# A change to a kernel

A Trainium2 kernel in Tile. Each change is traced through the code before it is run; then its result is given, and at the end why.

## The inputs

From the reference program:

~~~python
D_MODEL = 1024
BATCH = 1
SEQ = 512
DEPTH = 2
CTX_LEN = 256
GRID_W = 64
N_EVEN = (DEPTH + 1) // 2
N_ODD = DEPTH // 2
EPS = 1e-6
MLA_HEADS = 8
QK_NOPE = 64
QK_ROPE = 32
QK_HEAD = QK_NOPE + QK_ROPE
V_HEAD = 64
Q_LORA = 384
KV_LORA = 256
ROPE_BASE = 10000.0
Q_BLOCK = 128
FNET_GROUPS = 4
FNET_GROUP_W = 128
FNET_W = FNET_GROUPS * FNET_GROUP_W
CONF_GROUPS = 4
CONF_W = 512
CONF_WIDTH = 31
SC_W = 512
SC_WIDTH = 3
D_FF = -(-8 * D_MODEL // (3 * 256)) * 256
EVEN_KV_END = Q_LORA + KV_LORA + QK_ROPE
EVEN_IN = EVEN_KV_END + FNET_W
EVEN_MIX = MLA_HEADS * V_HEAD + FNET_W
ODD_IN = 2 * CONF_W + 3 * SC_W
ODD_MIX = CONF_W + SC_W
kernel_name = 'hybrid_mla_fnet_conformer_shortconv_dit'
_drawn_inputs = setup_inputs
def setup_inputs(seed: int = 0) -> dict:
    key = jax.random.key(seed)
    keys = iter(jax.random.split(key, 40))
    def normal(shape, scale):
        return jax.random.normal(next(keys), shape, jnp.float32) * scale
    def gain(shape):
        return 1.0 + 0.05 * jax.random.normal(next(keys), shape, jnp.float32)
    E, O, L, D = N_EVEN, N_ODD, DEPTH, D_MODEL
    return {
        'x': normal((BATCH, SEQ, D), 1.0),
        'c': normal((BATCH, D), 1.0),
        'ctx': normal((BATCH, CTX_LEN, D), 1.0),
        'c_ctx': normal((D,), 1.0),
        'ada_w': normal((L, D, 6 * D), 0.5 * D ** -0.5),
        'ada_b': normal((L, 6 * D), 0.02),
        'norm1_g': gain((L, D)),
        'norm2_g': gain((L, D)),
        'ffn_w1': normal((L, D, D_FF), D ** -0.5),
        'ffn_w3': normal((L, D, D_FF), D ** -0.5),
        'ffn_w2': normal((L, D_FF, D), D_FF ** -0.5),
        'a_w_in': normal((E, D, EVEN_IN), D ** -0.5),
        'a_q_ln_g': gain((E, Q_LORA)),
        'a_kv_ln_g': gain((E, KV_LORA)),
        'a_w_uq': normal((E, Q_LORA, MLA_HEADS, QK_HEAD), Q_LORA ** -0.5),
        'a_w_uk': normal((E, KV_LORA, MLA_HEADS, QK_NOPE), KV_LORA ** -0.5),
        'a_w_uv': normal((E, KV_LORA, MLA_HEADS, V_HEAD), KV_LORA ** -0.5),
        'a_q_norm_g': gain((E, QK_HEAD)),
        'a_k_norm_g': gain((E, QK_HEAD)),
        'a_w_out': normal((E, EVEN_MIX, D), EVEN_MIX ** -0.5),
        'b_w_in': normal((O, D, ODD_IN), D ** -0.5),
        'b_conf_dw': normal((O, CONF_WIDTH, CONF_W), CONF_WIDTH ** -0.5),
        'b_conf_dw_b': normal((O, CONF_W), 0.02),
        'b_conf_ln_g': gain((O, CONF_W)),
        'b_conf_ln_b': normal((O, CONF_W), 0.02),
        'b_sc_dw': normal((O, SC_WIDTH, SC_W), SC_WIDTH ** -0.5),
        'b_w_out': normal((O, ODD_MIX, D), ODD_MIX ** -0.5),
    }
def setup_inputs(seed=0):
    import zlib
    import numpy as np
    out = dict(_drawn_inputs(seed))
    spreads = {}
    factors = {'ctx': 7.054,
     'c_ctx': 2.785,
     'a_q_ln_g': 8.0,
     'a_kv_ln_g': 8.0,
     'a_w_uq': 3.09,
     'a_w_uk': 3.393,
     'a_q_norm_g': 8.0,
     'a_k_norm_g': 8.0,
     'b_conf_dw_b': 8.0,
     'b_conf_ln_g': 49.45,
     'b_conf_ln_b': 122.67,
     'norm2_g': 5.574}
    for name, (base, spread) in spreads.items():
        noise = np.random.default_rng([zlib.crc32(name.encode()), seed]).standard_normal(out[name].shape)
        drawn = base * np.exp(spread * noise) if base else spread * noise
        out[name] = jnp.asarray(drawn.astype(out[name].dtype))
    for name, factor in factors.items():
        out[name] = (out[name] * factor).astype(out[name].dtype)
    return out
~~~

## The kernel

This version passes the check below. Parts that the changes do not touch are left out, as marked.

~~~python
from contextlib import ExitStack
import numpy as np
import concourse.bass as bass
import concourse.tile as tile
from concourse import mybir
from concourse._compat import with_exitstack
F32 = mybir.dt.float32
F32R = mybir.dt.float32r
BF16 = mybir.dt.bfloat16
AF = mybir.ActivationFunctionType
ALU = mybir.AluOpType
AX = mybir.AxisListType
PSUM = bass.MemoryType.PSUM
P = 128
D = 1024
KT = 8
S = 512
HS = 256
CT = 256
NK = CT + S
NH = 8
DH = 96
# ... lines 23 to 42 stand in the diff
    ("ada_b", 96), ("norm1", 16), ("norm2", 16), ("qln", 3), ("kvln", 2), ("qg", 1), ("kg", 1),
    ("dw", 124), ("dwb", 4), ("lng", 4), ("lnb", 4), ("scdw", 12),
):
    _VEC[_n] = (_off, _w)
    _off += _w
NVEC = _off
@with_exitstack
# ... lines 50 to 56 stand in the diff
    const = ctx.enter_context(tc.tile_pool(name="const", bufs=1))
    units = ctx.enter_context(tc.tile_pool(name="units", bufs=3))
    big = ctx.enter_context(tc.tile_pool(name="big", bufs=1))
    tmp = ctx.enter_context(tc.tile_pool(name="tmp", bufs=4))
    sm = ctx.enter_context(tc.tile_pool(name="sm", bufs=4))
    pp = ctx.enter_context(tc.tile_pool(name="pp", bufs=8, space=PSUM))
    uid = [0]
    def nm(base):
        uid[0] += 1
        return f"{base}_{uid[0]}"
    def ps(shape=(P, S)):
        return pp.tile([P, S], F32, tag="ps", name=nm("ps"))
    def t2k(n=S):
        return tmp.tile([P, n], F32, tag="t", bufs=TB, name=nm("t"))
    def slot(i, shape, dt=F32):
        return big.tile(shape, dt, tag=f"S{i}", name=nm(f"s{i}"))
    def f32(ap):
        return ap.bitcast(F32)
# ... lines 75 to 84 stand in the diff
    def raw_unit(src, n):
        raw = units.tile([P, D], F32, tag="wraw", bufs=RB, name=nm("wraw"))
        nc.sync.dma_start(raw[:, :n], src)
        return raw
    def mm3(o, wh, wl, ah, al, start, stop):
        T.matmul(o, wh, ah, start=start, stop=False)
        T.matmul(o, wh, al, start=False, stop=False)
        T.matmul(o, wl, ah, start=False, stop=stop)
    ones = const.tile([P, P], F32, name="ones")
    V.memset(ones, 1.0)
    sel = const.tile([P, 2], F32, name="sel")
    V.memset(sel, 0.0)
# ... lines 97 to 100 left out
    scb = const.tile([P, D], F32, name="scb")
    crow = units.tile([P, D], F32, tag="ada", bufs=AB, name="crow")
    nc.sync.dma_start(crow[0:1, :], cc[0:1, :])
    A.activation(crow[0:1, :], crow[0:1, :], AF.Silu)
    X = [const.tile([P, S], F32, name=f"x{k}") for k in range(KT)]
    for k in range(KT):
        nc.sync.dma_start(X[k], xT[k])
# ... lines 108 to 114 left out
    def rsqrt_small(dst, src, n):
        G.tensor_tensor(dst, src, nhalf.to_broadcast([P, n]), ALU.pow)
    def ada_tile(dst, idx, src, scv, raw=None, pin=False):
        if raw is None:
            raw = units.tile([P, D], F32, tag="ada", bufs=AB, name=nm("ada"))
            nc.sync.dma_start(raw, src)
        i = V.tensor_tensor_reduce(raw, raw, scv, 1.0, vc("ada_b", idx), ALU.mult, ALU.add, accum_out=dst)
# ... lines 122 to 124 left out
        if c % 2 and (c < 16 or 24 <= c < 40):
            g = vc("norm1", l * 8 + c // 2) if c < 16 else vc("norm2", l * 8 + (c - 24) // 2)
            A.activation(dst, dst, AF.Identity, scale=g, bias=g)
    mods = {}
    def ada_jobs(l, key, base, n, pin=True):
        m = const.tile([P, n], F32, name=f"m_{l}_{key}")
        mods[l, key] = m
        return [lambda j=j: ada_tile(m[:, j:j + 1], l * 48 + base + j, ada[l * 48 + base + j], scb, pin=pin)
                for j in range(n)]
    def shift_col(m):
        return lambda k: m[:, 2 * k:2 * k + 1]
    def scale_col(m):
        return lambda k: m[:, 2 * k + 1:2 * k + 2]
    bg = []
    def pump(n):
        for _ in range(min(n, len(bg))):
            bg.pop(0)()
    def rstd_1(stat_mms, n, count):
        nt = n // P
        st = ps()
        for t in range(nt):
            stat_mms(st[:, 2 * t:2 * t + 2], t)
        ms = sm.tile([P, 4], F32, tag="ms", name=nm("ms"))
        V.tensor_scalar(ms[:, :nt], st[:, 0:2 * nt:2], 1.0 / count, EPS, ALU.mult, ALU.add)
        r = sm.tile([P, 4], F32, tag="r", name=nm("r"))
        rsqrt_small(r[:, :nt], ms[:, :nt], nt)
        return r
    def rstd_2(r, n):
        b = ps()
        for t in range(n // P):
            T.matmul(b[:, t * P:(t + 1) * P], r[:, t:t + 1].to_broadcast([P, P]), ident, start=True, stop=True)
        return b
    def acc_stats(acc):
        return lambda o, t: T.matmul(o, acc[:, t * P:(t + 1) * P], ones[:, 0:2], start=True, stop=True)
    def rb_copy(b, n):
# ... lines 160 to 169 stand in the diff
        hh = [slot(0, [P, 4, S], F32R), slot(1, [P, 4, S], F32R)]
        hl = [slot(2, [P, 4, S], F32R), slot(3, [P, 4, S], F32R)]
        return (lambda k, a=0, b=S: hh[k // 4][:, k % 4, a:b]), (lambda k, a=0, b=S: hl[k // 4][:, k % 4, a:b])
# ... lines 173 to 186 stand in the diff
            self.tiles(i, NK2, KT)
        def tiles(self, i, k0, k1):
# ... lines 189 to 195 stand in the diff
    def tick():
        for d in list(delayed):
            d[0] -= 1
            if d[0] <= 0:
                delayed.remove(d)
                d[1]()
    def flush():
        while delayed:
            tick()
    def residual(m, psum, gcol, a, b, sq):
        V.scalar_tensor_tensor(X[m][:, a:b], psum, gcol, X[m][:, a:b], ALU.mult, ALU.add)
        if sq is None:
            return
        if m == 0:
            accs[sq] = tmp.tile([P, S], F32, tag="acc", bufs=1, name=nm("acc"))
            A.activation(accs[sq][:, a:b], X[m][:, a:b], AF.Square)
        else:
            s = t2k()
            A.activation(s[:, a:b], X[m][:, a:b], AF.Square)
            V.tensor_add(accs[sq][:, a:b], accs[sq][:, a:b], s[:, a:b])
    cps = [ps(), ps()]
    for i in range(2):
        T.matmul(cps[i], ones[0:1, :], crow[0:1, i * S:(i + 1) * S], start=True, stop=True)
    wps = ps()
    def warm(n, src):
        for _ in range(n):
            T.matmul(wps[:, :P], ones, src[:, :P], start=True, stop=True)
    acc0 = tmp.tile([P, S], F32, tag="acc", bufs=1, name="acc0")
    for k in range(KT):
        q = acc0 if k == 0 else t2k()
        tc.keep_in_program_order(A.activation(q, X[k], AF.Square))
        if k > 0:
            warm(WU[0] if k < KT - 1 else WU[1], X[k])
            V.tensor_add(acc0, acc0, q)
    for i in range(2):
        tc.keep_in_program_order(A.copy(scb[:, i * S:(i + 1) * S], cps[i]))
    m0 = const.tile([P, 16], F32, name="m0")
    h_hi, h_lo = alloc_h()
    wkv = [slot(4 + i, [P, 4, 2, 256], F32R) for i in range(2)]
    wkr = slot("6a", [P, KT, 2, 32], F32R)
    sccb = slot("6b", [P, D])
    wfn = [slot(7 + i, [P, 2, 2, S], F32R) for i in range(4)]
    def wkvt(k, hl, i):
        return wkv[k // 4][:, k % 4, hl, i * P:(i + 1) * P] if i < 2 else wkr[:, k, hl, :]
    cqw = {}
    kv_ps, kr_ps, fn_ps = [], None, []
    for k in range(KT):
        apair = slot((11, 12, 13)[k % 3], [P, 2, D])
        for s in range(2):
            nc.sync.dma_start(apair[:, s, :], ada[2 * k + s])
        raw = units.tile([P, D], F32, tag="wraw", bufs=RB, name=nm("wraw"))
        nc.sync.dma_start(raw[:, :800], w_in0[k])
        parts = ((wkv[k // 4][:, k % 4], raw[:, :256]), (wkr[:, k], raw[:, 256:288]), (wfn[k // 2][:, k % 2], raw[:, 288:800]))
        def hi_parts():
            for d, r in parts:
                A.copy(d[:, 0, :], r)
        def lo_parts():
            for d, r in parts:
                (G if d is parts[1][0] else V).tensor_sub(d[:, 1, :], r, f32(d[:, 0, :]))
# ... lines 255 to 258 left out
        if k == 0:
            r0 = rstd_1(acc_stats(acc0), S, D)
            warm(WU[2], X[0])
            b = rstd_2(r0, S)
            warm(WU[3], X[1])
            kv_ps = [ps(), ps()]
            kr_ps = ps()
            fn_ps = [ps() for _ in range(4)]
# ... lines 267 to 269 left out
        norm_tile(X[k], b if k == 0 else rb0, scale_col(m0)(k), shift_col(m0)(k), h_hi(k), h_lo(k))
        if k in CQK:
            cqw[len(cqw)] = unit(w_cq[len(cqw)], D)
        if k == 0:
            lo_parts()
            rb0 = tmp.tile([P, S], F32, tag="acc", bufs=1, name="rb0")
            A.copy(rb0, b)
        st, sp = k == 0, k == KT - 1
        for i in range(2):
            mm3(kv_ps[i], wkvt(k, 0, i), wkvt(k, 1, i), h_hi(k), h_lo(k), st, sp)
        mm3(kr_ps[:32], wkvt(k, 0, 2), wkvt(k, 1, 2), h_hi(k), h_lo(k), st, sp)
        for i in range(4):
            c = slice(i * P, (i + 1) * P)
            mm3(fn_ps[i], wfn[k // 2][:, k % 2, 0, c], wfn[k // 2][:, k % 2, 1, c], h_hi(k), h_lo(k), st, sp)
    kr = const.tile([P, 6, 32], F32, name="kr")
    def kr_tok(p, t0, nt):
        kT = t2k()
        A.copy(kT[:32, :nt * P], p[:32, :nt * P])
        o = ps()
        def piece(t):
            T.transpose(o[:, t * 32:(t + 1) * 32], kT[:32, t * P:(t + 1) * P], ident[:32, :32])
# ... lines 291 to 297 left out
    s9, s10 = slot(9, [P, 2048], F32R), slot(10, [P, 2048], F32R)
    ckv_h, ckv_l = (t[:, :2 * NK].rearrange("p (i c) -> p i c", i=2) for t in (s9, s10))
    xf = slot(7, [P, 4, S])
    r_kv = sm.tile([P, 6], F32, tag="r_kv", bufs=1, name="r_kv")
    r_q = sm.tile([P, 4], F32, tag="r_q", bufs=1, name="r_q")
    def evac_lat(psums, n, hi, lo, gname, r_dst, count):
        sqt = []
        for i, p in enumerate(psums):
            q = t2k()
            A.activation(q[:, :n], p[:, :n], AF.Square)
# ... lines 308 to 312 left out
            A.activation(hi[i], p[:, :n], AF.Identity, scale=g)
            if lo is None:
                continue
            V.scalar_tensor_tensor(lo[i], p[:, :n], g, f32(hi[i]), ALU.mult, ALU.subtract)
        nt = n // P
        st = ps()
        def piece(t, i):
            T.matmul(st[:, 2 * t:2 * t + 2], sqt[i][:, t * P:(t + 1) * P], ones[:, 0:2],
                     start=(i == 0), stop=(i == len(sqt) - 1))
            if t == nt - 1 and i == len(sqt) - 1:
                ms = sm.tile([P, 4], F32, tag="ms", name=nm("ms"))
# ... lines 324 to 329 left out
    for i in range(4):
        A.copy(xf[:, i, :], fn_ps[i])
# ... lines 332 to 346 left out
    def weave(main, *fillers):
        n = len(main)
        done = [0] * len(fillers)
        for i, m in enumerate(main):
            m()
            for j, f in enumerate(fillers):
# ... lines 353 to 357 left out
    A.activation(sccb, sccb, AF.Silu)
    cx = slot(13, [P, KT, CT])
# ... lines 360 to 362 left out
    def ctx_ada(k, s):
        def f():
# ... lines 365 to 367 left out
            if s == 0:
                cst["a"] = slot((11, 12, None, 14, 2, 3, 2, 3)[k], [P, 2, D])
# ... lines 370 to 372 left out
    def ctx_sq(k):
        def f():
            if k == 0:
                cst["acc"] = tmp.tile([P, S], F32, tag="acc", bufs=1, name="cacc")
                A.activation(cst["acc"][:, :CT], cx[:, 0, :], AF.Square)
            else:
                q = t2k()
                A.activation(q[:, :CT], cx[:, k, :], AF.Square)
                V.tensor_add(cst["acc"][:, :CT], cst["acc"][:, :CT], q[:, :CT])
        return f
    def ctx_s1():
        cst["dg"] = rstd_1(acc_stats(cst["acc"][:, :CT]), CT, D)
    def ctx_s2():
        cst["rb"] = rb_copy(rstd_2(cst["dg"], CT), CT)
    def ctx_h(k):
        def f():
            if k == 0:
                cst["h"] = [slot(i, [P, KT, CT], F32R) for i in (2, 3)]
            hh, hl = cst["h"]
            norm_tile(cx[:, k, :], cst["rb"], scale_col(cm)(k), shift_col(cm)(k), hh[:, k, :], hl[:, k, :])
        return f
    cq_ps = []
    def cq_unit(i):
        def f():
            wh, wl = cqw.get(i) or unit(w_cq[i], D)
            p = ps()
            for k in range(KT):
                c = slice(k * P, (k + 1) * P)
                mm3(p, wh[:, c], wl[:, c], h_hi(k), h_lo(k), k == 0, k == KT - 1)
# ... lines 402 to 405 left out
    ada_c = [ctx_ada(k, s) for k in range(KT) for s in range(2)]
    csq = [ctx_sq(k) for k in range(KT)]
    cjobs = csq[:4] + ada_c[:4] + csq[4:] + ada_c[4:8] + [ctx_s1] + ada_c[8:12] + [ctx_s2] + ada_c[12:]
    cjobs += [ctx_h(k) for k in range(KT)]
# ... lines 410 to 413 left out
    s14 = slot(14, [P, 3, S])
    cq_t = [s14[:, i, :] for i in range(3)]
    def out_proj(w_src, nk, hi, lo, gcol, sq, nxt=None):
        ust = {}
        pm = 8 // nk
        def step(m, a, b, k0=0, k1=nk):
            def f():
                if m // pm not in ust:
                    ust[m // pm] = unit(w_src[m // pm], D)
                wh, wl = ust[m // pm]
                if ("p", m) not in ust:
                    ust["p", m] = ps()
                p = ust["p", m][:, a:b]
                for k in range(k0, k1):
                    c = slice(((m % pm) * nk + k) * P, ((m % pm) * nk + k + 1) * P)
                    mm3(p, wh[:, c], wl[:, c], hi(k, a, b), lo(k, a, b), k == 0, k == nk - 1)
                if k1 == nk:
                    residual(m, p, gcol[:, m:m + 1], a, b, sq)
            return f
        if nxt is None:
# ... lines 434 to 436 left out
        steps = early + [step(m, 0, S, nk - 1 if m < len(early) else 0) for m in range(h)] + [step(m, 0, HS) for m in range(h, 8)]
        tail = [step(m, HS, S) for m in range(h, 8)]
        tail.insert(a2, lambda: nxt.s2(0))
        tail.insert(a1, lambda: nxt.s1(0))
        return steps + tail + [lambda: nxt.s3(0)]
    yf_h = slot(11, [P, 4, S], F32R)
    yf_l = slot(12, [P, 4, S], F32R)
    fst = {}
    def f_load():
        fst["cs"] = slot(8, [P, 4, 512])
# ... lines 447 to 517 left out
    def kv_a(t):
        def f():
            tc_ = slice(t * P, (t + 1) * P)
            ukh, ukl = kst["uk"]
            kp = ps()
            for i in range(2):
                c = slice(i * S, (i + 1) * S)
                mm3(kp, ckv_h[:, i, tc_], ckv_l[:, i, tc_], ukh[:, c], ukl[:, c], i == 0, i == 1)
            rc = r_kv[:, t:t + 1]
            q = t2k()
            A.activation(q, kp, AF.Square, scale=rc)
            ss = sm.tile([P, NH], F32, tag="ss", name=nm("ss"))
            V.reduce_sum(ss, q.rearrange("p (h c) -> p h c", c=64), axis=AX.X)
            V.tensor_scalar(ss, ss, krs[:, t:t + 1], 1.0 / DH, ALU.add, ALU.mult)
            rh = sm.tile([P, NH], F32, tag="rh", name=nm("rh"))
# ... lines 533 to 535 left out
    def kv_v(t):
        def f():
            tc_ = slice(t * P, (t + 1) * P)
            uvh, uvl = kst["uv"]
            rc = r_kv[:, t:t + 1]
            vp = ps()
            for i in range(2):
                c = slice(i * S, (i + 1) * S)
                mm3(vp, ckv_h[:, i, tc_], ckv_l[:, i, tc_], uvh[:, c], uvl[:, c], i == 0, i == 1)
            A.activation(vh[t], vp.rearrange("p (h c) -> p h c", c=64), AF.Identity, scale=rc)
        return f
    def kv_b(t):
        def f():
            kp, rh = kst[t]
            rs = sm.tile([P, NH], F32, tag="rs", name=nm("rs"))
            V.tensor_scalar(rs, rh, r_kv[:, t:t + 1], None, ALU.mult)
            if ktok[t // 2] is None:
                ktok[t // 2] = slot((1, 0, 3)[t // 2], [P, 2, NH, DH])
# ... lines 554 to 560 left out
    def q_load():
        u = slot(1, [P, 2, 768])
        nc.sync.dma_start(u, w_uq[0:2].rearrange("i p c -> p i c"))
        kst["uq"] = [u[:, 0, :], u[:, 1, :], raw_unit(w_uq[2], 768)]
    def q_a(t):
        def f():
            uq = kst["uq"]
            tc_ = slice(t * P, (t + 1) * P)
            ss = sm.tile([P, NH], F32, tag="ss", name=nm("ss"))
            qps = []
            for hf in range(2):
                p = ps()
                c = slice(hf * 384, (hf + 1) * 384)
                for i in range(3):
                    T.matmul(p[:, :384], cq_t[i][:, tc_], uq[i][:, c], start=(i == 0), stop=(i == 2))
                qps.append(p)
                q = t2k()
                A.activation(q[:, :384], p[:, :384], AF.Square, scale=r_q[:, t:t + 1])
                V.reduce_sum(ss[:, hf * 4:hf * 4 + 4], q[:, :384].rearrange("p (h c) -> p h c", c=DH), axis=AX.X)
            V.tensor_scalar(ss, ss, 1.0 / DH, EPS, ALU.mult, ALU.add)
            rh = sm.tile([P, NH], F32, tag="rh", name=nm("rh"))
# ... lines 582 to 584 left out
    def q_b(t):
        def f():
            qps, rh = kst["q", t]
            rs = sm.tile([P, NH], F32, tag="rs", name=nm("rs"))
            V.tensor_scalar(rs, rh, r_q[:, t:t + 1], None, ALU.mult)
            if qtok[t // 2] is None:
                qtok[t // 2] = slot((7, 8)[t // 2], [P, 2, NH, DH])
            qd = qtok[t // 2][:, t % 2]
            for hf in range(2):
                V.tensor_mul(qd[:, hf * 4:hf * 4 + 4, :], qps[hf][:, :384].rearrange("p (h c) -> p h c", c=DH),
                             rs[:, hf * 4:hf * 4 + 4].unsqueeze(2).to_broadcast([P, 4, DH]))
            q1t, q2t = tabs["q"]
            r2 = t2k()
# ... lines 598 to 606 left out
    def ctx_proj():
        hc_h, hc_l = cst["h"]
        kvc_ps = [ps(), ps()]
        krc_ps = ps()
        for i in range(2):
            for k in range(KT):
                mm3(kvc_ps[i][:, :CT], wkvt(k, 0, i), wkvt(k, 1, i),
                    hc_h[:, k, :], hc_l[:, k, :], k == 0, k == KT - 1)
        for k in range(KT):
            mm3(krc_ps[:32, :CT], wkvt(k, 0, 2), wkvt(k, 1, 2), hc_h[:, k, :], hc_l[:, k, :], k == 0, k == KT - 1)
# ... lines 617 to 628 left out
    A.copy(identr, ident)
    def a_alloc():
        for i in (2, 13):
            kt = slot(i, [P, 2048], F32R)
            kTt.append(kt[:, :2 * NK].rearrange("p (s c) -> p s c", s=2))
            if i == 2:
                ost["nmx"] = kt[:, 2 * NK:2 * NK + 388].rearrange("p (t c) -> p t c", t=4)
                G.memset(f32(ost["nmx"]), 0.0)
            G.memset(f32(kTt[-1][96:97, 0, :]), 1.0)
        ost["qT"] = slot(14, [P, 2, 2, S], F32R)
        p5 = slot(5, [P, 2, D])
        ost["pb"] = [None, p5[:, 0], None, p5[:, 1], None, slot("6b", [P, D])]
    ost = {}
    def tr_evac(dst, o, n, p, g):
        A.activation(dst[0:96, 0, o:o + n], p[:96, :n], AF.Identity, scale=g)
        V.scalar_tensor_tensor(dst[0:96, 1, o:o + n], p[:96, :n], g, f32(dst[0:96, 0, o:o + n]),
                               ALU.mult, ALU.subtract)
    def a_trq(h):
        def f():
            qT = ost["qT"][:, h % 2]
            p = ps()
            for t in range(4):
                T.transpose(p[:96, t * P:(t + 1) * P], qtok[t // 2][:, t % 2, h, :], ident)
            tr_evac(qT, 0, S, p, vc("qg")[:96])
        return f
    def a_trk(h, a, n):
        def f():
            p = ps()
            for t in range(n):
                T.transpose(p[:96, t * P:(t + 1) * P], ktok[(a + t) // 2][:, (a + t) % 2, h, :], ident)
# ... lines 659 to 662 left out
    def a_max(h, tp):
        def f():
            kT, qT = kTt[h % 2], ost["qT"][:, h % 2]
            if tp == 0:
                ost["mx", h] = sm.tile([P, 8], F32, tag="mx", name=nm("mx"))
            mx = ost["mx", h]
            pb = ps()
            for s in range(2):
                t = tp * 2 + s
                p = ps()
                T.matmul(p, qT[:96, 0, t * P:(t + 1) * P], kT[:96, 0, 0:S], start=True, stop=True)
                T.matmul(pb[:, s * 256:(s + 1) * 256], qT[:96, 0, t * P:(t + 1) * P], kT[:96, 0, S:NK],
                         start=True, stop=True)
                V.reduce_max(mx[:, t:t + 1], p, axis=AX.X)
            V.reduce_max(mx[:, 4 + 2 * tp:6 + 2 * tp], pb.rearrange("p (s c) -> p s c", c=256), axis=AX.X)
# ... lines 678 to 681 left out
    def a_row(h):
        def f():
            qT = ost["qT"][:, h % 2]
            p = ps()
            for t in range(4):
                T.matmul(p[:97, t * P:(t + 1) * P], ost["nmx"][:, t, :], identr, start=True, stop=True)
            A.copy(qT[96:97, 0, :], p[96:97, :])
        return f
    def a_score(h, tp):
        def f():
            kT, qT = kTt[h % 2], ost["qT"][:, h % 2]
            raw = ost["pb"][(3 * h + tp) % 6]
            if raw is None:
                raw = units.tile([P, D], F32, tag="wraw", bufs=RB, name=nm("praw"))
            for s in range(2):
                t = tp * 2 + s
                c = slice(t * P, (t + 1) * P)
                p = ps()
                T.matmul(p, kT[:97, 0, c], qT[:97, 0, :], start=True, stop=False)
                T.matmul(p, kT[:96, 0, c], qT[:96, 1, :], start=False, stop=False)
                T.matmul(p, kT[:96, 1, c], qT[:96, 0, :], start=False, stop=True)
                A.activation(raw[:, s * S:(s + 1) * S], p, AF.Exp, scale=float(DH) ** -0.5)
            ost["p", h, tp] = raw
        return f
    def a_av(j, tp):
        def f():
            if tp == 0:
                ost["o", j], ost["su", j] = ps(), ps()
            p, su = ost["o", j], ost["su", j]
            for s in range(2):
                t = tp * 2 + s
                for x in range(2):
                    T.matmul(p[64 * x:64 * x + 64, :], vh[t][:, 2 * j + x, :], ost["p", 2 * j + x, tp][:, s * S:(s + 1) * S],
                             start=(t == 0), stop=(t == 5))
            for s in range(2):
                for x in range(2):
                    g = 32 * (2 * x + s)
                    T.matmul(su[g:g + 32, :], ones[:, 0:32], ost["p", 2 * j + x, tp][:, s * S:(s + 1) * S],
                             start=(tp == 0), stop=(tp == 2), tile_position=(0, g))
            if tp == 2:
                ost["sr", j] = t2k()
                A.copy(ost["sr", j], su)
                ost["or"] = t2k()
                A.copy(ost["or"], p)
        return f
    def a_nrm(j, i):
        def f():
            if i == 0:
                st = ps()
                for t in range(4):
                    T.matmul(st[:, 2 * t:2 * t + 2], ost["sr", j][:, t * P:(t + 1) * P], sel, start=True, stop=True)
                r = sm.tile([P, 8], F32, tag="rs", name=nm("rs"))
                V.reciprocal(r, st[:, 0:8])
                ost["r"] = r
            elif i == 1:
                ost["rb"] = ps()
                for t in range(4):
                    for x in range(2):
                        T.matmul(ost["rb"][64 * x:64 * x + 64, t * P:(t + 1) * P],
                                 ost["r"][:, 2 * t + x:2 * t + x + 1].to_broadcast([P, 64]), ident, start=True, stop=True)
            else:
                if j % 2 == 0:
                    o_t.append(slot((9, 10)[j // 2], [P, 2, 2, S], F32R))
                d = o_t[j // 2][:, j % 2]
                V.tensor_mul(ost["or"], ost["or"], ost["rb"])
                split(d[:, 0, :], d[:, 1, :], ost["or"])
# ... lines 748 to 754 left out
    for h in range(NH):
        made = {f"s{i}": a_score(h, i) for i in range(3)}
        if h + 1 < NH:
            made.update(m0=a_max(h + 1, 0), m1=a_max(h + 1, 1), row=a_row(h + 1))
        if h + 2 < NH:
            made.update(tq=a_trq(h + 2), tk=a_trk(h + 2, 2, 4), tc=a_trk(h + 2, 0, 2))
        j = h // 2
        made.update({f"v{i}": a_av(j, i) for i in range(3)})
        if j > 0:
            made.update({f"p{i}": a_av(j - 1, i) for i in range(3)})
            made.update({f"n{i}": a_nrm(j - 1, i) for i in range(3)})
        asteps += [made[x] for x in (EVEN_ORDER, ODD_ORDER)[h % 2].split() if x in made]
    g1s = ada_jobs(0, "g1", 16, 8)
# ... lines 768 to 780 stand in the diff
            raw = raw_unit(src, D)
            u = slot(i, [P, 2, D], F32R)
            split(u[:, 0, :], u[:, 1, :], raw)
            head.append((u[:, 0, :], u[:, 1, :]))
        return head
    oout = out_proj(w_out0, 8, mix(0), mix(1), mods[0, "g1"], "n2_0", n2_0)
    end = {f"p{i}": a_av(NH // 2 - 1, i) for i in range(3)}
    end.update({f"n{i}": a_nrm(NH // 2 - 1, i) for i in range(3)})
    last, pos = [], 0
    for x in END_ORDER.split():
        if x == "O":
            last.append(oout[pos])
            pos += 1
        else:
            last.append(end[x])
    weave(last, (g1s + s2s)[SA1:])
# ... lines 797 to 799 left out
    def proj(srcs, nrm, done, first=3, lo_eng=None, head=()):
        hh, hl = nrm.h
        n = len(srcs)
        head = list(head)
        head += [unit(s, D, lo_eng) for s in srcs[len(head):first]]
        pss = [ps() for _ in range(first)]
        def mm(u, k, a, b):
            c = slice(k * P, (k + 1) * P)
            wh, wl = head[u]
            mm3(pss[u][:, a:b], wh[:, c], wl[:, c], hh(k, a, b), hl(k, a, b), k == 0, k == KT - 1)
        for k in range(KT):
            for u in range(first):
                mm(u, k, 0, HS)
            if k == PH[0]:
                nrm.s1(1)
            if k == PH[1]:
                nrm.s2(1)
                nrm.s3(1)
        for u in range(first):
            for k in range(KT):
                mm(u, k, HS, S)
            done(u, pss[u])
        for i in range(first, n):
            wh, wl = unit(srcs[i], D, lo_eng)
            p = ps()
            for k in range(KT):
# ... lines 826 to 834 stand in the diff
                s = t2k()
                A.activation(s, p, AF.Silu)
                held[f] = s
# ... lines 838 to 871 stand in the diff
    bg.extend(ada_jobs(0, "g2", 40, 8))
    bg.extend(ada_jobs(1, "s1", 0, 16))
    bg.extend(ada_jobs(1, "g1", 16, 8))
    bg.extend(ada_jobs(1, "s2", 24, 16))
    bg.extend(ada_jobs(1, "g2", 40, 8))
    n1_1 = ffn(0, n2_0, head0, "n1_1",
               lambda: Norm("n1_1", mods[1, "s1"]))
    cbuf = slot(12, [P, 2, 1028])
    sc_h = slot(13, [P, 4, S], F32R)
    sc_l = slot(14, [P, 4, S], F32R)
    cf = {}
    st1 = {}
# ... lines 884 to 896 left out
    def conv_jobs(j, cp):
        acc = ps()
        both = slot(8 + j, [P, 2, S])
# ... lines 900 to 903 left out
        def first():
            A.activation(acc, cp[:, 0:S], AF.Identity, scale=vec[:, o:o + 1], bias=vc("dwb", j))
        def tap(dst, src, w):
            V.scalar_tensor_tensor(dst, cp[:, w:w + S], vec[:, o + w:o + w + 1], src, ALU.mult, ALU.add)
        def gtap(w):
            d = part if w == nd else cbuf[:, w % 2, 516:516 + S]
            A.activation(d, cp[:, w:w + S], AF.Identity, scale=vec[:, o + w:o + w + 1])
            if w > nd:
                G.tensor_add(part, part, d)
# ... lines 913 to 926 left out
    def ln(j):
        acc = st1["acc", j]
        p = ps()
        T.matmul(p, ones, acc, start=True, stop=True)
        V.scalar_tensor_tensor(acc, p, -1.0 / P, acc, ALU.mult, ALU.add)
        q = t2k()
        A.activation(q, acc, AF.Square)
        def s1():
            dg = rstd_1(acc_stats(q), S, P)
            later(1, lambda: s2(dg))
        def s2(dg):
            V.tensor_mul(acc, acc, rstd_2(dg, S))
            y = t2k()
            A.activation(y, acc, AF.Silu, scale=vc("lng", j), bias=vc("lnb", j))
            cf[j] = slot((4, 5, "6a", 7)[j], [P, 2, S], F32R)
            split(cf[j][:, 0, :], cf[j][:, 1, :], y)
        later(1, s1)
    order = [(x, int(g[1])) for g in MIX_ORDER.split() for x in ("ga" if g[0] == "G" else "cxb")]
    uidx = {"a": 0, "g": 4, "b": 8, "c": 12, "x": 16}
    def done1(i, p):
        kind, j = order[i]
        if kind == "g":
            s = t2k()
            A.activation(s, p, AF.Sigmoid)
            st1["g"] = s
        elif kind == "a":
            cp = slot((4, 5, "6a", 7)[j], [P, 542])
            G.memset(cp[:, 0:15], 0.0)
            G.memset(cp[:, 527:542], 0.0)
            V.tensor_mul(cp[:, 15:527], p, st1["g"])
            cq_.append(conv_jobs(j, cp))
        elif kind == "c":
            s = t2k()
            A.copy(s, p)
            st1["c"] = s
        elif kind == "x":
            u = cbuf[:, 0, 0:514]
            G.memset(u[:, 0:1], 0.0)
            G.memset(u[:, 513:514], 0.0)
            V.tensor_mul(u[:, 1:513], p, st1["c"])
            o = _VEC["scdw"][0] + 3 * j
            y = t2k()
            A.activation(y, u[:, 0:512], AF.Identity, scale=vec[:, o:o + 1])
# ... lines 970 to 972 left out
        else:
            y = t2k()
            V.tensor_mul(y, p, st1["y"])
            split(sc_h[:, j, :], sc_l[:, j, :], y)
        cpump(PU)
        gpump(GU)
        tick()
    proj([w_in1[uidx[k] + j] for k, j in order], n1_1, done1, lo_eng=G)
    g1b = mods[1, "g1"]
    for f in out_proj(w_out1[1], 4, lambda k, a, b: sc_h[:, k, a:b], lambda k, a, b: sc_l[:, k, a:b], g1b, None):
        f()
        cpump(PU)
        gpump(GU)
# ... lines 986 to 992 stand in the diff
    ffn(1, n2_1, head1)
def _consts():
    t = np.arange(S)
    inv = (np.float32(10000.0) ** (-np.arange(8, dtype=np.float32) / np.float32(8))).astype(np.float32)
    ang = np.concatenate([(t // 64).astype(np.float32)[:, None] * inv, (t % 64).astype(np.float32)[:, None] * inv], -1)
    rope = np.concatenate([np.cos(ang), np.sin(ang)], -1).astype(np.float32)
    rope = rope.reshape(4, P, 32).transpose(1, 0, 2)
    i = np.arange(P)
    a = 2 * np.pi * np.outer(i, i) / P
    d128 = (np.concatenate([np.cos(a), np.sin(a)], 1) / np.sqrt(P)).astype(np.float32)
    a = 2 * np.pi * (np.outer(np.arange(S), np.arange(257)) % S) / S
    dft = (np.concatenate([np.cos(a), np.sin(a[:, 1:256])], 1) / np.sqrt(S)).astype(np.float32)
    return rope, d128, dft.reshape(4, P, 512).transpose(1, 0, 2), np.eye(P, dtype=np.float32)
def _unit_cols(w, m):
    k, n = w.shape
    return w.reshape(k // P, P, n // m, m).transpose(2, 1, 0, 3).reshape(n // m, P, (k // P) * m)
def kernel(**inputs):
    import concourse.bacc as _bacc
    from concourse.bass_utils import run_bass_kernel_spmd as _run
    v = {k: np.asarray(a) for k, a in inputs.items()}
    def cols(a):
        return a.reshape(-1, P).T
# ... lines 1015 to 1018 left out
        ordr += [base + 16 + i for i in range(8)]
    ada = v["ada_w"].reshape(2, D, 48, P).transpose(0, 2, 3, 1)[:, ordr].reshape(96, P, D)
    ada_b = v["ada_b"].reshape(2, 48, P)[:, ordr].reshape(96, P).T
    one = np.ones(32, np.float32)
    dw = v["b_conf_dw"][0].reshape(31, 4, P).transpose(2, 1, 0).reshape(P, 124)
    scdw = v["b_sc_dw"][0].reshape(3, 4, P).transpose(2, 1, 0).reshape(P, 12)
    def gcol(a):
        return np.concatenate([a[:64], one, one])[:, None]
    vecs = np.concatenate([
        ada_b, cols(v["norm1_g"]), cols(v["norm2_g"]), cols(v["a_q_ln_g"]), cols(v["a_kv_ln_g"]),
        gcol(v["a_q_norm_g"][0]), gcol(v["a_k_norm_g"][0]), dw, cols(v["b_conf_dw_b"]), cols(v["b_conf_ln_g"]),
        cols(v["b_conf_ln_b"]), scdw], 1)
    rope, d128, dft, ident = _consts()
# ... lines 1032 to 1037 stand in the diff
        "cc": np.stack([v["c"][0], v["c_ctx"]]),
        "ada": ada,
        "vecs": vecs,
        "rows": np.concatenate([v["a_q_norm_g"], v["a_k_norm_g"]], 1),
        "rope": rope, "ident": ident, "dft128": d128, "dft": dft,
        "w_in0": wi[:, 384:].reshape(8, P, 800),
        "w_cq": _unit_cols(wi[:, :384], P),
        "w_uq": v["a_w_uq"][0].reshape(3, P, 768),
        "w_uk": v["a_w_uk"][0].reshape(2, P, 512).transpose(1, 0, 2).reshape(P, 1024),
        "w_uv": v["a_w_uv"][0].reshape(2, P, 512).transpose(1, 0, 2).reshape(P, 1024),
# ... lines 1048 to 1058 stand in the diff
        feed[f"in_{name}"] = a
        args.append(nc.dram_tensor(f"in_{name}", a.shape, mybir.dt.from_np(a.dtype), kind="ExternalInput").ap())
    args.append(nc.dram_tensor("out_0", (8, P, S), F32, kind="ExternalOutput").ap())
    with tile.TileContext(nc) as tc:
        tile_dit(tc, *args)
    r = _run(nc, [feed], core_ids=[0])
    got = np.asarray(r.results[0]["out_0"])
    return np.ascontiguousarray(got.reshape(D, S).T)[None]
~~~

## The check

Each version is built for the chip and then run in the instruction-level simulator with its race detector on. The run must end, and the outputs must be finite and agree with the reference within bounds. A version can fail by a data race, a semaphore race, a deadlock, NaN or inf, wrong values, a read of memory that it has not written, or a refusal by the build. The simulator fills memory that was never written with NaN and refuses most reads of bytes that still belong to an earlier tile. Tile gives a tile its slot at its first write; tiles of one tag take their slots in the order in which the code first writes them, while other ready work may be reordered; a deadlock over slots is found when the kernel is built.

## Change 1, to the kernel above

~~~diff
--- before.py
+++ after.py
@@ -23,20 +23,23 @@
 FF = 22
 EPS = 1e-6
 NPIN = 1
+NF = 5
 WU = (2, 0, 8, 9)
 DR, CQK = 7, (4, 6, 7)
 GT, GU = (3, 4, 7, 5), 4
 OH = {8: (5, 1, 2), 4: (2, 1, 2)}
-FH = (5, 14)
 PH = (2, 3)
-HU, NF, NK2 = (14, 13, 8), 5, 5
+HU, NK2 = (14, 13, 8), 5
 EVEN_ORDER = "m0 p1 p2 s0 m1 s1 s2 n0 tk row n1 n2 tq tc"
 ODD_ORDER = "s0 s1 m0 s2 m1 v0 row tk tc tq"
 END_ORDER = "p1 p2 O n0 O n1 n2 O O O"
 OA = 4
 MIX_ORDER = "G0 G3 G2 C0 G1 C2 C3 C1"
 SA0, SA1, SC, PU, RB, TB, AB = 1, 20, 15, 6, 3, 5, 2
-W2CHUNKS = ((0, 8), (8, 8), (16, 6))
+SEGS = ((0, 8), (8, 7), (15, 7))
+NPL = 3
+UB = 5
+TS = 3
 _VEC = {}
 _off = 0
 for _n, _w in (
@@ -50,7 +53,7 @@
 def tile_dit(
     ctx: ExitStack, tc: tile.TileContext,
     xT, ctxT, cc, ada, vecs, rows, rope, ident_in, dft128, dft,
-    w_in0, w_cq, w_uq, w_uk, w_uv, w_out0, w_in1, w_out1, w1, w3, w2, out,
+    w_in0, w_cq, w_uq, w_uk, w_uv, w_out0, w_in1, w_out1, w1, w3, w13, w2, out,
 ):
     nc = tc.nc
     V, A, G, T = nc.vector, nc.scalar, nc.gpsimd, nc.tensor
@@ -75,10 +78,12 @@
     def split(hi, lo, src, eng=None):
         A.copy(hi, src)
         (eng or V).tensor_sub(lo, src, f32(hi))
+    def hilo():
+        return (units.tile([P, D], F32R, tag="whi", bufs=UB, name=nm("whi")),
+                units.tile([P, D], F32R, tag="wlo", bufs=UB, name=nm("wlo")))
     def unit(src, n, lo_eng=None, parts=P):
         raw = units.tile([P, D], F32, tag="wraw", bufs=RB, name=nm("wraw"))
-        hi = units.tile([P, D], F32R, tag="whi", name=nm("whi"))
-        lo = units.tile([P, D], F32R, tag="wlo", name=nm("wlo"))
+        hi, lo = hilo()
         nc.sync.dma_start(raw[:, :n], src)
         split(hi[:, :n], lo[:, :n], raw[:, :n], lo_eng)
         return hi, lo
@@ -160,10 +165,14 @@
         rb = tmp.tile([P, HS], F32, tag="rb", bufs=2, name=nm("rb"))
         A.copy(rb[:, :n], b[:, :n])
         return rb
-    def norm_tile(xk, rb, gp, sh, hi, lo):
+    def norm_tile(xk, rb, gp, sh, hi, lo, full=None):
         n = xk.shape[-1]
         t = t2k()
         V.scalar_tensor_tensor(t[:, :n], xk, gp, rb, ALU.mult, ALU.mult)
+        if full is not None:
+            A.activation(full, t[:, :n], AF.Identity, bias=sh)
+            split(hi, lo, full)
+            return
         A.activation(hi, t[:, :n], AF.Identity, bias=sh)
         V.scalar_tensor_tensor(lo, t[:, :n], sh, f32(hi), ALU.add, ALU.subtract)
     def alloc_h():
@@ -173,14 +182,16 @@
     accs = {}
     HALF = ((0, HS), (HS, S))
     class Norm:
-        def __init__(self, sq, m):
-            self.sq, self.m, self.dg, self.h = sq, m, {}, None
+        def __init__(self, sq, m, full=None):
+            self.sq, self.m, self.dg, self.h, self.full, self.fslots = sq, m, {}, None, None, full
         def s1(self, i):
             a, b = HALF[i]
             self.dg[i] = rstd_1(acc_stats(accs[self.sq][:, a:b]), HS, D)
         def s2(self, i):
             if self.h is None:
                 self.h = alloc_h()
+                if self.fslots is not None:
+                    self.full = [slot(i, [P, 4, S]) for i in self.fslots]
             self.rb = rb_copy(rstd_2(self.dg[i], HS), HS)
             self.tiles(i, 0, NK2)
         def s3(self, i):
@@ -189,7 +200,8 @@
             hh, hl = self.h
             a, b = HALF[i]
             for k in range(k0, k1):
-                norm_tile(X[k][:, a:b], self.rb, scale_col(self.m)(k), shift_col(self.m)(k), hh(k, a, b), hl(k, a, b))
+                full = None if self.full is None else self.full[k // 4][:, k % 4, a:b]
+                norm_tile(X[k][:, a:b], self.rb, scale_col(self.m)(k), shift_col(self.m)(k), hh(k, a, b), hl(k, a, b), full)
     delayed = []
     def later(n, fn):
         delayed.append([n, fn])
@@ -768,13 +780,13 @@
     s2s = ada_jobs(0, "s2", 24, 16)
     weave(pre, (g1s + s2s)[:SA0])
     weave(asteps, (g1s + s2s)[SA0:SA1])
-    n2_0 = Norm("n2_0", mods[0, "s2"])
+    n2_0 = Norm("n2_0", mods[0, "s2"], (5, 7))
     def mix(i):
         def f(k, a, b):
             return (yf_h, yf_l)[i][:, k, a:b] if k < 4 else o_t[(k - 4) // 2][:, k % 2, i, a:b]
         return f
     def ffn_srcs(l):
-        return [w[l, f] for f in range(FF) for w in (w1, w3)]
+        return [w[l, f] for f in range(NPL) for w in (w1, w3)]
     def head_units(l):
         head = []
         for i, src in zip(HU, ffn_srcs(l)):
@@ -826,9 +838,33 @@
                 c = slice(k * P, (k + 1) * P)
                 mm3(p, wh[:, c], wl[:, c], hh(k), hl(k), k == 0, k == KT - 1)
             done(i, p)
+    TSL = ((9, 10, 11, 12), (11, 12, 5, 7))
+    GSL = ((4, 6, 5, 7), (4, 6, 9, 10))
+    def winograd_forms(l, nrm):
+        lo4, hi4 = nrm.full
+        left, right = slice(0, HS), slice(HS, S)
+        V.tensor_sub(lo4[:, :, left], lo4[:, :, right], lo4[:, :, left])
+        V.tensor_sub(lo4[:, :, right], hi4[:, :, right], lo4[:, :, right])
+        V.tensor_sub(hi4[:, :, right], hi4[:, :, right], lo4[:, :, left])
+        V.tensor_sub(hi4[:, :, left], hi4[:, :, left], hi4[:, :, right])
+        th = [slot(i, [P, 4, S], F32R) for i in TSL[l][:2]]
+        tl = [slot(i, [P, 4, S], F32R) for i in TSL[l][2:]]
+        for x in (1, 0):
+            for c in (right, left):
+                split(th[x][:, :, c], tl[x][:, :, c], nrm.full[x][:, :, c])
+        return th, tl
     def ffn(l, nrm, head, sq_next=None, make_next=None):
         gt = {}
         held = {}
+        njob = [0]
+        def gslot(f):
+            i = next(f - a for a, n in SEGS if a <= f < a + n)
+            if GSL[l][i // 2] == 6:
+                gt[f] = slot(("6a", "6b")[i % 2], [P, 2, S], F32R)
+            elif i % 2 == 0:
+                d = slot(GSL[l][i // 2], [P, 2, 2, S], F32R)
+                gt[f], gt[f + 1] = d[:, 0], d[:, 1]
+            return gt[f]
         def done(i, p):
             f = i // 2
             if i % 2 == 0:
@@ -838,34 +874,108 @@
                 return
             g = t2k()
             V.tensor_mul(g, p, held.pop(f))
-            if f in (4, 5):
-                gt[f] = slot(("6a", "6b")[f % 2], [P, 2, S], F32R)
-            elif f % 2 == 0:
-                d = slot(4 + f // 2, [P, 2, 2, S], F32R)
-                gt[f], gt[f + 1] = d[:, 0], d[:, 1]
-            split(gt[f][:, 0, :], gt[f][:, 1, :], g)
-            pump(2)
+            d = gslot(f)
+            split(d[:, 0, :], d[:, 1, :], g)
         proj(ffn_srcs(l), nrm, done, NF, head=head)
+        hh, hl = nrm.h
+        th, tl = winograd_forms(l, nrm)
+        left, right = (0, HS), (HS, S)
+        def h_op(x, half):
+            return lambda kk: (hh(4 * x + kk, *half), hl(4 * x + kk, *half))
+        def t_op(x, half):
+            return lambda kk: (th[x][:, kk, half[0]:half[1]], tl[x][:, kk, half[0]:half[1]])
+        def prep(f):
+            raw = slot((13, 14)[njob[0] % 2], [P, 4, S])
+            njob[0] += 1
+            nc.sync.dma_start(raw, w13[l, f - NPL].rearrange("p (q c) -> p q c", q=4))
+            a11, a12, a22, a21 = (raw[:, q, :] for q in range(4))
+            s13 = units.tile([P, D], F32, tag="wraw", bufs=RB, name=nm("s13"))
+            s24 = units.tile([P, D], F32, tag="wraw", bufs=RB, name=nm("s24"))
+            G.tensor_add(s13[:, :S], a21, a22)
+            G.tensor_sub(s13[:, S:], a11, a21)
+            V.tensor_sub(s24[:, :S], s13[:, :S], a11)
+            V.tensor_sub(s24[:, S:], a12, s24[:, :S])
+            u24, ua, u13 = hilo(), hilo(), hilo()
+            u22 = slot(8, [P, 2, S], F32R)
+            split(*ua, raw[:, 0:2, :].rearrange("p q c -> p (q c)"))
+            split(*u24, s24)
+            split(*u13, s13)
+            split(u22[:, 0, :], u22[:, 1, :], a22)
+            def w(u, o):
+                return lambda kk: tuple(x[:, o + kk * P:o + (kk + 1) * P] for x in u)
+            return {"a11": w(ua, 0), "a12": w(ua, S), "s1": w(u13, 0), "s3": w(u13, S), "s2": w(u24, 0), "s4": w(u24, S),
+                    "a22": w((u22[:, 0, :], u22[:, 1, :]), 0)}
+        def prod(o, wf, bf, start):
+            for kk in range(4):
+                wh, wl = wf(kk)
+                bh, bl = bf(kk)
+                for i, (w, b) in enumerate(((wh, bh), (wh, bl), (wl, bh))):
+                    T.matmul(o, w, b, start=start and kk == 0 and i == 0, stop=kk == 3 and i == 2, skip_group_check=True)
+        def phase_a(f):
+            w = prep(f)
+            b1, b2, b3 = ps(), ps(), ps()
+            m6, c11, m7, m5 = b1[:, :HS], b1[:, HS:], b2[:, :HS], b3[:, :HS]
+            prod(m6, w["s2"], t_op(1, right), True)
+            prod(c11, w["a11"], h_op(0, left), True)
+            q, c = t2k(), t2k()
+            A.copy(q[:, HS:], c11)
+            V.tensor_add(q[:, :HS], q[:, HS:], m6)
+            prod(m7, w["s3"], t_op(0, right), True)
+            V.tensor_add(c[:, HS:], q[:, :HS], m7)
+            prod(m5, w["s1"], t_op(0, left), True)
+            V.tensor_add(c[:, HS:], c[:, HS:], m5)
+            def phase_b():
+                prod(c11, w["a12"], h_op(1, left), False)
+                prod(m7, w["a22"], t_op(1, left), False)
+                V.tensor_add(c[:, :HS], q[:, :HS], m7)
+                prod(m5, w["s4"], h_op(1, right), False)
+                V.tensor_add(q[:, HS:], q[:, :HS], m5)
+                A.activation(q[:, :HS], c11, AF.Silu)
+                A.activation(q[:, HS:], q[:, HS:], AF.Silu)
+                V.tensor_mul(c, c, q)
+                d = gslot(f)
+                split(d[:, 0, :], d[:, 1, :], c)
+            return phase_b
         g2 = mods[l, "g2"]
-        for mt in range(KT):
-            chunks = [unit(w2[l, mt, :, a:a + n, :], n * P) for a, n in W2CHUNKS]
-            p = ps()
-            nxt = None
-            if mt == KT - 1 and make_next is not None:
+        nxt = None
+        for a, n in SEGS:
+            pend = None
+            for f in range(max(a, NPL), a + n):
+                b = phase_a(f)
+                if pend is not None:
+                    pend()
+                pend = b
+            pend()
+            last = a + n == FF
+            wu = {}
+            if a == 0:
+                pump(8)
+            def down(mt, c0, c1, p):
+                if mt not in wu:
+                    wu[mt] = unit(w2[l, mt, :, a:a + n, :], n * P)
+                wh, wl = wu[mt]
+                for kk in range(n):
+                    c = slice(kk * P, (kk + 1) * P)
+                    mm3(p[:, c0:c1], wh[:, c], wl[:, c], gt[a + kk][:, 0, c0:c1], gt[a + kk][:, 1, c0:c1], kk == 0, kk == n - 1)
+                residual(mt, p[:, c0:c1], g2[:, mt:mt + 1], c0, c1, sq_next if last else None)
+                if last and sq_next is None:
+                    nc.sync.dma_start(out[mt, :, c0:c1], X[mt][:, c0:c1])
+            split_from = KT if not last else KT - 1 if make_next is None else KT - TS
+            for mt in range(split_from):
+                down(mt, 0, S, ps())
+                pump(3)
+            if split_from == KT:
+                continue
+            if make_next is not None:
                 pump(len(bg))
                 nxt = make_next()
-            for hf, (a, b) in enumerate(((0, S),) if mt < KT - 1 else HALF):
-                for ci, ((wh, wl), (k0, n)) in enumerate(zip(chunks, W2CHUNKS)):
-                    for kk in range(n):
-                        f = k0 + kk
-                        c = slice(kk * P, (kk + 1) * P)
-                        mm3(p[:, a:b], wh[:, c], wl[:, c], gt[f][:, 0, a:b], gt[f][:, 1, a:b], f == 0, f == FF - 1)
-                        if nxt is not None and hf == 1 and f in FH:
-                            (nxt.s1, nxt.s2)[FH.index(f)](0)
-                residual(mt, p[:, a:b], g2[:, mt:mt + 1], a, b, sq_next)
-                if sq_next is None:
-                    nc.sync.dma_start(out[mt, :, a:b], X[mt][:, a:b])
-            pump(2)
+            pss = {mt: ps() for mt in range(split_from, KT)}
+            for mt in range(split_from, KT):
+                down(mt, 0, HS, pss[mt])
+            for i, mt in enumerate(range(split_from, KT)):
+                down(mt, HS, S, pss[mt])
+                if nxt is not None and i < 2:
+                    (nxt.s1, nxt.s2)[i](0)
         if nxt is not None:
             nxt.s3(0)
         return nxt
@@ -986,7 +1096,7 @@
         tick()
     cpump(200)
     flush()
-    n2_1 = Norm("n2_1", mods[1, "s2"])
+    n2_1 = Norm("n2_1", mods[1, "s2"], (9, 10))
     head1 = head_units(1)
     for f in out_proj(w_out1[0], 4, lambda k, a, b: cf[k][:, 0, a:b], lambda k, a, b: cf[k][:, 1, a:b], g1b, "n2_1", n2_1):
         f()
@@ -1032,6 +1142,7 @@
     wi = v["a_w_in"][0]
     def out_units(w):
         return w.reshape(2, 4, P, 4, 2, P).transpose(0, 3, 2, 4, 1, 5).reshape(2, 4, P, D)
+    w1, w3 = (np.stack([_unit_cols(v[k][l], P) for l in range(2)]) for k in ("ffn_w1", "ffn_w3"))
     arrays = {
         "xT": v["x"][0].T.reshape(8, P, S),
         "ctxT": v["ctx"][0].T.reshape(8, P, CT).transpose(1, 0, 2),
@@ -1048,11 +1159,11 @@
         "w_out0": _unit_cols(np.concatenate([v["a_w_out"][0][512:], v["a_w_out"][0][:512]]), P),
         "w_in1": _unit_cols(v["b_w_in"][0], P),
         "w_out1": out_units(v["b_w_out"][0]),
-        "w1": np.stack([_unit_cols(v["ffn_w1"][l], P) for l in range(2)]),
-        "w3": np.stack([_unit_cols(v["ffn_w3"][l], P) for l in range(2)]),
+        "w1": w1[:, :NPL], "w3": w3[:, :NPL],
+        "w13": np.concatenate([w1[:, NPL:], w3[:, NPL:, :, 512:], w3[:, NPL:, :, :512]], 3),
         "w2": np.stack([_unit_cols(v["ffn_w2"][l], P).reshape(8, P, FF, P) for l in range(2)]),
     }
-    nc = _bacc.Bacc("TRN2", target_bir_lowering=False, num_devices=1)
+    nc = _bacc.Bacc("TRN2", target_bir_lowering=False, num_devices=1, dynamic_dma_scratch_size=1024)
     feed, args = {}, []
     for name, a in arrays.items():
         a = np.ascontiguousarray(a)
~~~

### Trace

1. Hunks in order.
- Constants: `NF` stays 5; `SEGS`, `NPL=3`, `UB=5`, `TS=3` are new; `FH` and `W2CHUNKS` go.
- Signature: `w13` enters between `w3` and `w2`.
- `hilo()`: tags `whi`/`wlo` go from 3 to 5 buffers.
- `norm_tile` and `Norm`: optional fp32 copy `full`, in slots (5,7) for layer 0 and (9,10) for layer 1.
- `ffn_srcs`: only 3 f's, 6 units.
- `winograd_forms`: slots `TSL`.
- `ffn`: `prep`, `prod`, two phases, segmented down projection, new `pump` counts.
- Host: `w1`/`w3` cut to 3, `w13` packed, DMA scratch 1024.

2. Is the algebra right? `w13` is w1 (1024 columns), w3[512:], w3[:512], so q=0..3 gives a11, a12, a22, a21, as unpacked. `s13` holds S1=a21+a22 and S3=a11-a21; `s24` holds S2=S1-a11 and S4=a12-S2. With B11, B12 in `lo4` and B21, B22 in `hi4`, the forms run in this order: lo.left=B12-B11=T1; lo.right=B22-B12=T3; hi.right=B22-T1=T2; hi.left=B21-T2=-T4. Each statement reads values not yet overwritten, or the new T1/T2 that it wants.

3. Outputs. m6=S2·T2, c11=a11·B11, q.left=M1+M6, m7=S3·T3, m5=S1·T1, c.right=M1+M6+M7+M5=C22. Phase b: c11+=a12·B21 gives C11; m7+=a22·(-T4), so c.left=C21; m5+=S4·B22, so q.right=C12. `A.activation(q[:, :HS], c11` overwrites q.left after both V reads of it. The sign of T4 agrees with the addition, so values close.

4. Written bits in b1. m6 takes columns 0:256 and c11 takes 256:512 of one bank. m6 starts first; then c11's start clears the whole bank's bits, per the Trainium skill's PSUM page, but not the data, and m6 gets no further matmul. c11's bits stay set until `prod(c11, w["a12"], ..., False)`, which adds. The reverse order would break c11. Both groups are TensorE writes to one tile in queue order, and TensorE matmuls complete in program order. No start touches b1 between phases; phase_a(f+1) has other banks. m7 and m5 sit alone in b2 and b3. Sums on V take one PSUM operand each. PE against A or V in one bank is serialised by Tile.

5. PSUM count. phase_a(f+1) is traced before phase_b(f): 3+3=6 of 8. In the last segment there are 3 `pss`, plus `rstd_1` and `rstd_2`: 5. In `proj` there are 5 plus 2: 7. All fit.

6. Do `whi`/`wlo` with 5 slots deadlock? Trip f=3 takes ua, u24, u13. Trip f=4: u13(3) has its last read in m5 of phase_a(3); ua(3) and u24(3) live on to phase_b(3). The need is 2+3=5. Trip f=5 waits for phase_b(3), which is traced earlier. At segment ends `pend()` frees all before `unit(w2...)`. The final split holds 3 `wu` pairs. No cycle.

7. Does single-slot u22 in S8 deadlock? u22(4) in prep(4) must wait for u22(3), whose last read is in phase_b(3), traced after phase_a(4). phase_a(4) uses s2, a11, s3 and s1 only, never a22, and phase_b(3) needs nothing of trip 4's u22. The waiting A copy may be passed by ready work such as `A.copy(q[:, HS:], c11)`. raw(4) is held until then; raw(5) uses the slot of raw(3), whose u22 split is already done. For f=3, S8 held a head unit read only in `proj`. No cycle is found.

8. Tags `t` and `wraw`. q and c live over two trips make 4 of 5. `s13` and `s24` make two of three, freed by their splits, which depend only on step 6.

9. Gate slots. Layer 0: f=0,1 in slot 4; 2 in 6a; 3 in 6b; 4,5 in slot 5; 6,7 in slot 7. Slots 5 and 7 hold `full` until the forms are split into 9-12; f=4 is first written in phase_b(4), later. Segment (8,7): f=14 is i=6, slot 7, and sets gt[15] early; gslot(15) with i=0 resets it to slot 4. At the end gt[22] is unused. Layer 1 fulls are in 9,10, th in 11,12, tl in 5,7, gates in 4,6a/6b,9,10; cf in 4,5,6a,7 is read by the out projection before `ffn`. Disjoint where live.

10. Is `full` written before it is read? Half 0 comes from s2(0)/s3(0), half 1 from s2(1)/s3(1) inside `proj`; k runs 0..7. The forms follow `proj`. In layer 0, attention's slot 5 and 7 tiles were last read before the out projection's tail calls `nxt.s2(0)`.

11. Modulation jobs. There are 56. `pump(8)` after segment 0 writes all g2 columns before the first `down`; then 8·3=24 in segment 0 and 24 in segment 1: 8+48=56. s1 is complete before `make_next`.

12. Down projection. Each segment adds g2·partial to X; 8+7+7=22. The squares use `sq_next` only in the last segment. Left halves for mt 5,6,7 finish before `s1(0)`, which reads acc[:, 0:256]. h slots 0-3 are reused after the last phase_b. Layer 1 stores X only in the last segment, mt=7 in halves.

13. Host and shapes. Argument order w1, w3, w13, w2 matches. Indices reach w13[l,18] of 19. raw [P,4,512] is 8192 B, the size slots 13/14 already have. `proj` uses units 0..5 of 6.

14. Space. `whi`/`wlo` add 4·4096=16384 B. The scratch, 16 KiB before by the Trainium skill's SBUF page, falls to 1024 and frees 15360 B. Net is +1024 B. Printed: units 60 KiB, big about 120, tmp 14, const about 24, near 218 of 223 KiB; hidden const tiles keep the total from being formed. Every printed DMA is on `nc.sync`, so the small Pool scratch is not used by them. This stays open as the main risk.

15. Weighing. No data race, cycle or unwritten read is found. The riskiest access is the resumed c11 accumulation beside m6, closed by m6 being started before c11 in queue order. The remaining doubts are SBUF space and the resumed groups, for which `skip_group_check=True` is passed. The forecast is a pass, with a build refusal as the likeliest alternative.

Verdict before the run: it passes the check (chance of passing: 79 in 100).

### Result

The version passed the check. It also gave the right result on a Trainium2 chip.

## Why change 1 passed

A near version read memory that it had not written, or went out of bounds:

~~~text
RuntimeError: Attempt to read data for sbuf tensor m_0_g2_2687 (id: 340) accessed memory that's uninitialized
~~~

From that version to this one:

~~~diff
--- before.py
+++ after.py
@@ -949,4 +949,6 @@
             last = a + n == FF
             wu = {}
+            if a == 0:
+                pump(8)
             def down(mt, c0, c1, p):
                 if mt not in wu:
~~~

The weak point is when the modulation columns are made. `residual` reads `g2[:, mt:mt+1]`, and those columns exist only once jobs in `bg` have run. The old `done` called `pump(2)` for each gate tile, so they were made long before the down projection. The new `done` and `phase_b` pump nothing.

The queue holds 8+16+8+16+8 = 56 jobs, and the first 8 write layer 0's g2. `if a == 0:` with `pump(8)` runs them before the first `down(0, 0, S, ps())`. Each later `pump(3)` comes after its `down`.

Without those two lines, `down(0, ...)` reads column 0 of `m_0_g2` before any job has been traced. The three jobs that write columns 0 to 2 follow it, so no read-after-write dependency exists. The near version's message names `m_0_g2_2687` as uninitialized. It gives no column; column 0 is likely, because column 1 is made before `down(1, ...)`.

The rule comes from the code and the message: the code that writes a tile must be issued before the code that reads it. Layer 1 is safe even without the added lines: 48 jobs run by `pump(3)` in the first two segments, and the last 8 run by the `pump(3)` calls after `down(0, ...)` to `down(2, ...)` of the last one, so `pump(len(bg))` finds none left.

The trace in hindsight. The forecast was right. Step 11 decided it: `pump(8)` writes all eight g2 columns before the first `down`, and 8+24+24 = 56 recounts. The pass settles the space left open in step 14, the resumed groups marked `skip_group_check=True`, and the slot cycles of steps 6 and 7. Step 14 could not form its total because const lines were left out. Step 7 assumed that the waiting A copy may be passed; no such passing is needed, since u22's split is the last in `prep` and phase_a reads only the earlier ones. The closing ranking put c11's resumed group first and did not name the g2 read as a risk.

To carry over. When a restructured loop drops or moves the calls that drain a queue of deferred jobs, count the jobs run before the first read of each tile they write, in trace order, and not only the total drained by the end.
